# A change to a kernel

A Trainium2 kernel in raw Bass. Each change is traced through the code before it is run; then its result is given, and at the end why.

## The inputs

From the reference program:

~~~python
D_MODEL = 2048
BATCH = 1
SEQ = 256
DEPTH = 1
PLE_DIM = 256
EPS = 1e-6
GM_CHUNK = 128
GM_GROUP_DIM = 128
GM_GROUPS = D_MODEL // 256
GM_WIDTH = GM_GROUPS * GM_GROUP_DIM
DN_HEAD_DIM = 128
DN_HEADS = D_MODEL // DN_HEAD_DIM
DN_WIDTH = DN_HEADS * DN_HEAD_DIM
DN_CONV = 4
DN_CHUNK = 64
D_FF = ((-(-(8 * D_MODEL) // 3) + 255) // 256) * 256
IN_SIZES = (2 * GM_WIDTH, 3 * DN_WIDTH, DN_WIDTH, DN_HEADS, DN_HEADS, 2 * D_MODEL)
IN_WIDTH = sum(IN_SIZES)
IN_SPLIT_POINTS = tuple(int(c) for c in np.cumsum(IN_SIZES)[:-1])
kernel_name = "hybrid_gmlp_gated_deltanet_block"
~~~

The reference program's inputs, by name, type and shape:

~~~text
x: float32 [1, 256, 2048]
p: float32 [1, 1, 256, 256]
norm_mix: float32 [1, 2048]
w_in: float32 [1, 2048, 14368]
gm_v_norm: float32 [1, 1024]
gm_w_s: float32 [1, 8, 128, 128]
gm_b_s: float32 [1, 8, 128]
dn_conv_w: float32 [1, 4, 6144]
dn_a_log: float32 [1, 16]
dn_dt_bias: float32 [1, 16]
dn_out_norm: float32 [1, 128]
w_branch_a: float32 [1, 1024, 2048]
w_branch_b: float32 [1, 2048, 2048]
w_out: float32 [1, 2048, 2048]
norm_ffn: float32 [1, 2048]
w_gate_up: float32 [1, 2048, 11264]
w_down: float32 [1, 5632, 2048]
ple_norm: float32 [1, 2048]
w_ple_gate: float32 [1, 2048, 2048]
w_ple_proj: float32 [1, 256, 2048]
norm_final: float32 [2048]
~~~

## The kernel

This version passes the check below. Parts that the changes do not touch are left out, as marked.

~~~python
import numpy as np
import concourse.bass as bass
from concourse import mybir
F32 = mybir.dt.float32
F32R = mybir.dt.float32r
ACT = mybir.ActivationFunctionType
ALU = mybir.AluOpType
ds = bass.ds
P = 128
SEQ = 256
D = 2048
TILES = SEQ // P
# ... lines 13 to 38 left out
FB = FF // COLS
# ... lines 40 to 44 left out
B11, B12, B21, B22, T1, T3, T2, T4 = range(8)
FORM_OF = {"a": B11, "b": T1, "c": B21, "d": B22, "e": T3, "g": T2, "h": T4}
PART_A, PART_B = 6, 5
FFN_ORDER = "a0b0c0d0e0gh0111111"
PAIRS = {**{f"ffn{i}": FFN_ORDER for i in range(1, PART_A)},
         "down_a0": "0000a0b0c0d0eg1ha1b1cd1hg1e111", "down_a1": "a0b0c0d0e0g0h0a0b1c1d1h1g1e111",
         **{f"ffn{i}": FFN_ORDER for i in range(PART_A, PART_A + PART_B)},
         "down_b0": "0000a0c0bd1h1egac1bd1h1ge1"}
PAIR_NAMES = list(PAIRS)
def pairs_of(names):
    return [(name, 1, len(PAIRS[name]), (1, 1)) for name in names]
PLAN = [("v", 1, 2 * HWIDE, (1, 1)), ("qkvz", NGROUPS, GH, (4, 4)), ("u", 1, 4 * HID, (2, 2)),
        ("mix", MB, MIX, (2, 2)), ("out", 1, MB * HWIDE, (2, 2)), ("ffn0", 1, 2 * HWIDE, (1, 1)),
        *pairs_of(PAIR_NAMES), ("down_b1", 1, 4 * PART_B, (1, 1)),
        ("proj", 1, 4, (1, 1)), ("ple", 1, 3 * HWIDE + 2 * HID, (3, 2))]
H0, PER, U0 = {}, {}, {}
_h, _u = 0, [0, 0]
for _name, _n, _per, _uses in PLAN:
    H0[_name], PER[_name], U0[_name] = _h, _per, (tuple(_u), _uses)
    _h += _n * _per
    _u = [_u[0] + _n * _uses[0], _u[1] + _n * _uses[1]]
TOTAL = _h
RAW_FROM = H0["ffn0"]
UNIT, PLACE, RAW, FORM, PLAIN, PAIR_UNITS = {}, [], {}, {}, {}, {}
for _name, _order in PAIRS.items():
    _counts, PAIR_UNITS[_name] = {"0": 0, "1": 0}, []
    for _n, _c in enumerate(_order):
        _h = H0[_name] + _n
        if _c in FORM_OF:
            if not PLACE or len(PLACE[-1]) == len(FORM_OF):
                PAIR_UNITS[_name].append(len(PLACE))
                PLACE.append({})
            _form = FORM_OF[_c]
            PLACE[-1][_form] = _h
            UNIT[_h] = (_form, len(PLACE) - 1)
        else:
            PLAIN[_h] = (int(_c), _counts[_c])
            _counts[_c] += 1
# ... lines 83 to 91 stand in the diff
S_EVENT = {**{(f"ffn{i}", 0): 0 for i in range(1, PART_A)}, ("down_a0", 0): 1, ("down_a1", 0): 1, ("down_a0", 1): 2, ("down_a1", 1): 2,
           **{(f"ffn{i}", 0): 3 for i in range(PART_A, PART_A + PART_B)}, ("down_b0", 0): 4, ("down_b0", 1): 5}
def raw_of(h):
    return RAW[h] if isinstance(h, int) and h >= RAW_FROM else h
def form_of(r):
    return FORM[r] if isinstance(r, int) and r >= RAW_FROM else r
def pair_end(name, block):
    order = PAIRS[name]
    return H0[name] + max(n for n, c in enumerate(order) if c == str(block) or UNIT.get(H0[name] + n, (None,))[0] in ((B21, T4), (B22,))[block])
E0, L0 = {}, {}
_e, _l = 0, 0
for _name, _n, _low in (("qkvz", 8 * NGROUPS, 7 * NGROUPS), ("u", 4, 4)):
    E0[_name], L0[_name] = _e, _l
    _e, _l = _e + _n, _l + _low
def half_of(phase, i, n):
    return H0[phase] + PER[phase] * i + n
def use_of(phase, i, buf, n):
    base, per = U0[phase]
    return base[buf] + per[buf] * i + n
def build(nc, win, wba, wa, wb, wo, wgu, wd, wpg, wpp, xT_d, xk_d, pT_d, cols_d, hv_d, gmw_d, gmb_d, fin_d, out_d):
    scratch_m = nc.dram_tensor("inv_in", (8, 4, 32, 32), F32, kind="Internal").ap()
    scratch_g = nc.dram_tensor("gate_rows", (HEADS, SEQ), F32, kind="Internal").ap()
    scratch_x = nc.dram_tensor("inv_out", (8, 4, 8, 4, 32), F32, kind="Internal").ap()
    cursor = [(nc.sbuf_base + 63) // 64 * 64]
    def at(name, shape, dt, offset=None):
        size = int(np.prod(shape[1:])) * 4
        if offset is None:
            offset = cursor[0]
            cursor[0] += (size + 31) // 32 * 32
        return nc.alloc_sbuf_tensor_at(name, shape, dt, offset=offset)
    def sem(name):
        return nc.alloc_semaphore(name)
# ... lines 124 to 177 left out
    fx = shared("fx", [P, 4 * PART_A, 2, SEQ], F32R, 0)
    fhi, flo = fx[:, :, 0], fx[:, :, 1]
    slots = [shared(f"unit{n}", [P, HALF_K, COLS], F32, 48 + 4 * n) for n in range(6)]
    unit = {B11: slots[0], B12: slots[1], T1: slots[1], B21: slots[2], T4: slots[2], B22: slots[3], T3: slots[4], T2: slots[5]}
# ... lines 182 to 214 left out
    gate_sum = wide_t[0]
    up_sum = {i: wide_t[2 - i % 2] for i in range(FB // 2)}
# ... lines 217 to 229 left out
    hi_done, lo_done, half_used = sem("hi_done"), sem("lo_done"), sem("half_used")
# ... lines 231 to 236 left out
    sq_added, sq_summed, mean_inv, r_done = sem("sq_added"), sem("sq_summed"), sem("mean_inv"), sem("r_done")
    x0_sq, x0_hi, x0_lo = sem("x0_sq"), sem("x0_hi"), sem("x0_lo")
    ba_out, rcol_out, rcol_done = sem("ba_out"), sem("rcol_out"), sem("rcol_done")
    ba_dve, ba_act, tok_T, tok_done = sem("ba_dve"), sem("ba_act"), sem("tok_T"), sem("tok_done")
    tok_eg = sem("tok_eg")
    low_taken, part_summed, pw_low = sem("low_taken"), sem("part_summed"), sem("pw_low")
    pre_done, conv_mac, conv_done, conv_silu = sem("pre_done"), sem("conv_mac"), sem("conv_done"), sem("conv_silu")
    convv_silu = sem("convv_silu")
    qk_sq, g_stored, g_first_in, g_in = sem("qk_sq"), sem("g_stored"), sem("g_first_in"), sem("g_in")
    q_meaned, k_turned, k_summed, k_rooted, v_weighed, k_kept = (sem("q_meaned"), sem("k_turned"), sem("k_summed"), sem("k_rooted"),
                                                                 sem("v_weighed"), sem("k_kept"))
    diff_done, decay_done, qdec_done = sem("diff_done"), sem("decay_done"), sem("qdec_done")
    gram_m_out, gram_q_out, negm_done, qkT_done = sem("gram_m_out"), sem("gram_q_out"), sem("negm_done"), sem("qkT_done")
    vT_out, k_scaled, v_scaled = sem("vT_out"), sem("k_scaled"), sem("v_scaled")
    m_stored, m_in, x_inv, x_stored, invT_placed, inv_zero = (sem("m_stored"), sem("m_in"), sem("x_inv"), sem("x_stored"),
                                                           sem("invT_placed"), sem("inv_zero"))
    exp_done, q_folded, q_summed = sem("exp_done"), sem("q_folded"), sem("q_summed")
    fold_made = sem("fold_made")
    merge_out, merge_act, merge_dve = sem("merge_out"), sem("merge_act"), sem("merge_dve")
    delta_out, delta_act, delta_dve = sem("delta_out"), sem("delta_act"), sem("delta_dve")
    o_mean, o_root, o_turned, ps_free = sem("o_mean"), sem("o_root"), sem("o_turned"), sem("ps_free")
    o_squared, o_scaled, diagT_in, eye_made, diag_turned = sem("o_squared"), sem("o_scaled"), sem("diagT_in"), sem("eye_made"), sem("diag_turned")
    gm_masked, v_gelu, v_mean, v_root, v_normed = sem("gm_masked"), sem("v_gelu"), sem("v_mean"), sem("v_root"), sem("v_normed")
    u_scaled, u_gelu, sv_out, sv_biased, ya_dve, ya_hi, ya_lo = (sem("u_scaled"), sem("u_gelu"), sem("sv_out"), sem("sv_biased"),
                                                               sem("ya_dve"), sem("ya_hi"), sem("ya_lo"))
    z_silu, yb_hi, yb_lo = sem("z_silu"), sem("yb_hi"), sem("yb_lo")
    gate_sig, mix_prod, mix_turned, mix_hi, mix_lo = sem("gate_sig"), sem("mix_prod"), sem("mix_turned"), sem("mix_hi"), sem("mix_lo")
    res = {k: sem(k) for k in ("x", "turned", "sq", "added", "hi", "lo")}
    ff_silu, ff_prod, ff_turned, ff_hi, ff_lo = sem("ff_silu"), sem("ff_prod"), sem("ff_turned"), sem("ff_hi"), sem("ff_lo")
    p_in, p_hi, p_lo, pw_done = sem("p_in"), sem("p_hi"), sem("p_lo"), sem("pw_done")
# ... lines 267 to 274 stand in the diff
    out_dve, out_act, stored = sem("out_dve"), sem("out_act"), sem("stored")
    first_in, first_hi = sem("first_in"), sem("first_hi")
    UNITS = ((0, WIDE), (WIDE, WIDE), (2 * WIDE, WIDE), (3 * WIDE, COLS), (3 * WIDE + COLS, COLS))
    OUT_ACT, OUT_DVE, OUT_LAST = slice(0, 896), slice(896, 1792), slice(1792, D)
    def out_rows(m, part):
        return out_d[m * P:(m + 1) * P, part]
    def load_half(sp, src, row, h, n):
        if not (isinstance(h, int) and h < RING):
            sp.wait_ge(lo_done, form_of(raw_of(h) - RING) + 1)
        s = (raw_of(h) if isinstance(h, int) else n) % RING
        sp.dma_start(raw[:, s], src[ds(row, P), :].rearrange("p (k n) -> p k n", k=HALF_K)).then_inc(raw_in[s], 16)
    def unit_of(name, u):
        kt = 4 * u
        if name.startswith("ffn"):
            return ax, kt, 0, name
        return fx, kt, 1 - u, name
    def unit_row(name, u, b):
        k_half = 2 * u + (b in (B21, B22))
        second = b in (B12, B22)
        if name.startswith("ffn"):
            return wgu, ((int(name[3:]) + second * (FB // 2)) * HWIDE + k_half) * P
        part, pair = name[5], int(name[6])
        return wd, ((2 * pair + second) * HFFW + (2 * PART_A if part == "b" else 0) + k_half) * P
    def load_unit(sp, name, u, b):
        k = PAIR_UNITS[name][u]
        if k > 0:
            sp.wait_ge(lo_done, PLACE[k - 1][{B11: T1, B12: T1, B21: T4, B22: B22}[b]] + 1)
            if b in (B12, B22):
                sp.wait_ge(t_made, 2 * k)
        w, row = unit_row(name, u, b)
        sp.dma_start(unit[b][:], w[row:row + P, :].rearrange("p (k n) -> p k n", k=HALF_K)).then_inc(unit_in[b], 16)
    def load_x(eng, c):
        eng.dma_start(xT[:, X_PARTS[c]], xT_d[:, X_PARTS[c]]).then_inc(x_in[c], 16)
    def split_hi(act, phase, i, n):
        h, s = half_of(phase, i, n + LEAD), (H0[phase] + n + LEAD) % RING
        if isinstance(h, int):
            if h >= TOTAL:
                return
            s = h % RING
        if isinstance(h, int) and h in UNIT:
            b, k = UNIT[h]
# ... lines 316 to 326 stand in the diff
            nc.scalar.activation(whi[:, s], unit[b][:], ACT.Copy).then_inc(hi_done, 1)
            return
        if isinstance(h, int):
            src = raw_of(h) % RING
            act.wait_ge(raw_in[src], 16 * (raw_of(h) // RING + 1))
        else:
            src = s
            act.wait_ge(raw_in[src], i * (16 * PER[phase] // RING) + 16 * (H0[phase] // RING + (n + LEAD) // RING + 1))
        if not (isinstance(h, int) and h < RING):
            act.wait_ge(half_used, h - RING + 1)
        nc.scalar.activation(whi[:, s], raw[:, src], ACT.Copy).then_inc(hi_done, 1)
    def split_lo(dve, phase, i, n):
        h, s = half_of(phase, i, n + LEAD), (H0[phase] + n + LEAD) % RING
        if isinstance(h, int):
            if h >= TOTAL:
                return
            s = h % RING
        dve.wait_ge(hi_done, h + 1)
        if isinstance(h, int) and h in UNIT:
            src = unit[UNIT[h][0]][:]
        else:
            src = raw[:, raw_of(h) % RING if isinstance(h, int) else s]
        nc.vector.tensor_tensor(wlo[:, s], src, whi[:, s].bitcast(F32), ALU.subtract).then_inc(lo_done, 1)
    whi_w = whi[:].rearrange("p s (k a) n -> p s k (a n)", k=WIDE_K)
    wlo_w = wlo[:].rearrange("p s (k a) n -> p s k (a n)", k=WIDE_K)
    def times_high(o, s, kt, m, x, k, begin, end):
        return nc.tensor.matmul(o, whi[:, s, kt, m * P:(m + 1) * P], x[:, k].rearrange("p q n -> p (q n)"), start=begin, stop=end,
                                skip_group_check=True)
    def times_low(o, s, kt, m, x, k, begin, end):
        return nc.tensor.matmul(o[:, 0:SEQ], wlo[:, s, kt, m * P:(m + 1) * P], x[:, k, 0], start=begin, stop=end,
                                skip_group_check=True)
    def use_half(pe, phase, i, n, buf, first, last, h, x, rows=False, into=acc):
        s = half_of(phase, i, n) % RING if isinstance(i, int) else (H0[phase] + n) % RING
        if rows:
# ... lines 361 to 370 left out
            pe.wait_ge(lo_done, half_of(phase, i, n) + 1)
# ... lines 372 to 375 left out
        else:
# ... lines 377 to 382 left out
            def low(begin, end):
                pe.wait_ge(lo_done, half_of(phase, i, n) + 1)
# ... lines 385 to 417 left out
    with nc.Block() as block:
        @block.sync
        def _(sp):
# ... lines 421 to 450 left out
            for name in PAIR_NAMES:
                for u, k in enumerate(PAIR_UNITS[name]):
                    for b in (B12, B22, B11, B21):
                        last_use = PLACE[k - 1][{B11: T1, B12: T1, B21: T4, B22: B22}[b]] if k else H0["ffn0"] + 2
                        frees.setdefault(last_use, []).append((name, u, b))
            def load_units(before):
                for h in sorted(x for x in frees if x <= before):
# ... lines 458 to 464 left out
            def load_pair(name):
                for h in range(H0[name], H0[name] + PER[name]):
                    if h in PLAIN:
                        block, n = PLAIN[h]
                        w, row = unit_row(name, len(PAIR_UNITS[name]), B12 if block else B11)
# ... lines 470 to 472 left out
            for n in range(PER["down_b1"]):
                load_plain(H0["down_b1"] + n, wd, ((2 + n // (2 * PART_B)) * HFFW + 2 * PART_A + n % (2 * PART_B)) * P)
# ... lines 475 to 484 left out
        def _(pool):
# ... lines 486 to 545 left out
                load_rows(pool, d + 1, g_in)
                pool.wait_ge(delta_out, 5 * d + 3)
                keep_k(2 * d + 3)
                square_o(d)
            v0 += (NGROUPS - 1) * INV_STEPS
            invert(NGROUPS - 1, v0)
            v0 += INV_STEPS
            pool.wait_ge(conv_done, 12 * NGROUPS)
            chain(g.memset(eye, 0.0), v0 + 1)
            g.affine_select(out=eye, in_=eye, compare_op=ALU.not_equal, fill=1.0, base=0,
                            pattern=[[-1, P]], channel_multiplier=1).then_inc(eye_again, 1)
            pool.wait_ge(vT_out, NGROUPS)
            pool.dma_start(gmw[:], gmw_d).then_inc(gm_in, 16)
            pool.wait_ge(k_scaled, NGROUPS)
            pool.wait_ge(q_summed, 2 * NGROUPS)
            square_o(NGROUPS - 1)
            pool.wait_ge(delta_out, 5 * NGROUPS - 1)
            pool.dma_start(gmb[:].rearrange("p g n -> p (g n)"), gmb_d.to_broadcast([P, GM])).then_inc(gm_bias_in, 16)
            pool.wait_ge(gm_in, 16)
            g.affine_select(out=gmw[:], in_=gmw[:], compare_op=ALU.is_ge, fill=0.0, base=0,
                            pattern=[[0, GMT], [1, P]], channel_multiplier=-1).then_inc(gm_masked, 1)
            pool.wait_ge(sv_out, 1)
            pool.dma_start(xtok, xk_d).then_inc(x_again, 16)
            def residual(n):
                pool.wait_ge(sq_summed, n + 1)
                g.memset(sqsum[:], 0.0).then_inc(res["added"], 1)
                pool.wait_ge(res["added"], 9 * n + 1)
                for q in range(MB):
                    pool.wait_ge(res["sq"], MB * n + q + 1)
                    for a in range(2):
# ... lines 576 to 590 stand in the diff
            pool.wait_ge(half_used, H0["proj"])
            pool.dma_start(gfin[:], fin_d.to_broadcast([P, D])).then_inc(fin_in, 16)
            pool.wait_ge(fin_in, 16)
            for u, (c, w) in enumerate(UNITS[:-1]):
                for m in range(TILES):
                    pool.wait_ge(ple_sq, 2 * u + m + 1)
                    x = xtok[:, m, c:c + w]
                    g.tensor_tensor(x, x, gfin[:, c:c + w], ALU.mult).then_inc(ple_gain, 1)
        @block.tensor
        def _(pe):
            mm = nc.tensor.matmul
            def gemm(phase, i, n0, halves, buf, use, x, rows=False, after=None, h0=0):
                acc_free(pe, phase, i, buf, use)
                for n in range(halves):
                    use_half(pe, phase, i, n0 + n, buf, n == 0, n == halves - 1, h0 + n, x, rows)
                    if after and n in after:
                        after[n]()
            def sum_squares(n):
                for k in range(2):
                    last = mm(psf[0][:, 0:SEQ], ones[:], sqsum[:, k], start=(k == 0), stop=(k == 1))
                last.then_inc(sq_summed, 1)
            def beta_a():
                pe.wait_ge(inv_zero, 1)
                pe.wait_ge(wba_split, 2)
                for k in range(KD):
                    last = mm(ps[1][0:112, 0], wsp[:, k], ax[:, k].rearrange("p q n -> p (q n)"), start=(k == 0), stop=(k == KD - 1))
                last.then_inc(ba_out, 1)
            def r_columns():
                pe.wait_ge(r_done, 1)
                for m in range(TILES):
# ... lines 621 to 757 left out
            def stages(d, g, n0, width):
# ... lines 759 to 772 left out
            def group(g, d):
                for p in range(8):
                    after = {n: (lambda fs: lambda: [f() for f in fs])(fs) for n, fs in stages(d, g, p * HID, HID).items()}
# ... lines 776 to 795 left out
            def last_steps(n0, width):
                return {n: (lambda fs: lambda: [f() for f in fs])(fs) for n, fs in stages(NGROUPS - 1, None, n0, width).items()}
# ... lines 798 to 821 left out
            def turn_x(n, q):
# ... lines 823 to 827 left out
                last.then_inc(res["turned"], 1)
# ... lines 829 to 838 left out
            def turn_f(i):
                pe.wait_ge(ff_prod, i + 1)
                pe.wait_ge(ps_free, NGROUPS + 1 + MB + i)
                for x in range(8):
                    last = nc.tensor.transpose(psq[0][:, x], up_sum[i][:, x % 2, x // 2 * P:(x // 2 + 1) * P], eye)
# ... lines 844 to 859 left out
            def one_product(h, out, x, begin, end=True):
# ... lines 861 to 865 left out
                pe.wait_ge(lo_done, h + 1)
# ... lines 867 to 873 left out
            def form(name, h):
                b, k = UNIT[h]
                u = PAIR_UNITS[name].index(k)
                x, kt, slot, _ = unit_of(name, u)
                if b == T1:
                    pe.wait_ge(s_split, 2 * (S_EVENT[name, u] + 1))
                if b == B22 and u == 0:
                    acc_free(pe, name, 0, 1, 0)
                out, left = {B11: (ps[0][:, 0], a_block(x, kt, 0)), B21: (acc[0][:, 0], a_block(x, kt + 2, 0)),
                             B22: (acc[1][:, 0], s_form(slot, 3)), T1: (ps[1][:, 0], s_form(slot, 0)), T2: (ps[0][:, 1], s_form(slot, 1)),
                             T3: (ps[1][:, 1], s_form(slot, 2)), T4: (acc[0][:, 1], a_block(x, kt + 2, 1))}[b]
                one_product(h, out, left, u == 0 and b not in (B21, T4), u == len(PAIR_UNITS[name]) - 1 and b in (B11, T1, T2, T3))
            def pair(name, after={}, free_from=None):
                for n in range(PER[name]):
                    h = H0[name] + n
                    if h in PLAIN:
                        block, c = PLAIN[h]
                        if c == 0 and block == 0:
                            acc_free(pe, name, 0, 0, 0)
                        x = unit_of(name, 0)[0]
                        first = c == 0 and (True if block == 0 else (1,))
                        use_half(pe, name, 0, n, block, first, False, 2 * len(PAIR_UNITS[name]) + c, x, rows=True)
                    else:
                        if h == PLACE[PAIR_UNITS[name][0]][B11]:
                            pe.wait_ge(ps_free, free_from)
                            j = PAIR_NAMES.index(name)
                            if j:
                                pe.wait_ge(u_made, U_BASE[name])
                        form(name, h)
                    if n in after:
                        after[n]()
# ... lines 905 to 911 left out
            for i in range(1, PART_A):
                pair(f"ffn{i}", {13: turn_late(f"ffn{i}", i - 1)}, f_turned(i - 1))
            pe.wait_ge(ff_lo, PART_A - 1)
            pair("down_a0", {2: lambda: turn_f(PART_A - 1), 19: operand_ready(ff_lo, PART_A)}, f_turned(PART_A))
            pair("down_a1", {}, f_turned(PART_A))
            for i in range(PART_A, FB // 2):
                pair(f"ffn{i}", {13: turn_late(f"ffn{i}", i - 1)} if i > PART_A else {}, f_turned(max(i - 1, PART_A)))
            pe.wait_ge(ff_lo, FB // 2 - 1)
            pair("down_b0", {2: lambda: turn_f(FB // 2 - 1), 3: operand_ready(ff_lo, FB // 2)}, f_turned(FB // 2))
            gemm("down_b1", 0, 0, 2 * PART_B, 0, 0, fx, rows=True, after={2: lambda: turn_x(1, 0), 5: lambda: turn_x(1, 1)})
            gemm("down_b1", 0, 2 * PART_B, 2 * PART_B, 1, 0, fx, rows=True, after={1: lambda: turn_x(1, 2)})
# ... lines 923 to 939 left out
            for n in range(HID):
                pe.wait_ge(lo_done, half_of("ple", 0, n0 + n) + 1)
# ... lines 942 to 946 left out
            for m in range(TILES):
                for n in range(HID):
                    pe.wait_ge(lo_done, half_of("ple", 0, n0 + n) + 1)
# ... lines 950 to 952 left out
        def _(act):
# ... lines 954 to 1231 left out
            def x_high(n, q, gain):
                act.wait_ge(res["turned"], MB * n + q + 1)
# ... lines 1234 to 1249 left out
            def f_high(i):
                act.wait_ge(ff_turned, i + 1)
                f(fhi[:, 4 * (i % PART_A):4 * (i % PART_A) + 4], psv[0], ACT.Copy).then_inc(ff_hi, 1)
            def gate_silu(i, src):
                for m in range(TILES):
                    f(gate_sum[:, m], src[:, m], ACT.Silu, scale=rcol[:, m:m + 1]).then_inc(ff_silu, 1)
            def sums_high(event, slot, free=None):
                def stage():
                    if free is not None:
                        act.wait_ge(half_used, free + 1)
                    act.wait_ge(s_summed, 7 * event + 7)
                    f(sx[slot][:, :, 0], xsums[:], ACT.Copy).then_inc(s_split, 1)
# ... lines 1262 to 1276 left out
            def copy_p1(name, products):
                def stage():
                    act.wait_ge(half_used, PLACE[PAIR_UNITS[name][-1]][B11] + 1)
                    act.wait_ge(ff_prod, products)
                    act.wait_ge(res["x"], X_DONE[name])
                    f(gate_sum[:, 0], ps[0][:, 0], ACT.Copy).then_inc(p1_copied, 1)
                return stage
            def silu_sum(i):
                def stage():
                    act.wait_ge(sum_full, 2 * i - 1)
                    gate_silu(i, gate_sum)
# ... lines 1288 to 1290 left out
            def pair(name, stages):
                for n in range(PER[name]):
                    split_hi(act, name, 0, n)
                    for stage in stages.get(n, ()):
                        stage()
            def ffn(i, turned, extra={}):
                pair(f"ffn{i}", {3: (copy_p1(f"ffn{i}", i),), 14: ((turned_high(i - 1),) if turned else ()) + (silu_sum(i),), **extra})
# ... lines 1298 to 1302 left out
            pair("down_a0", {3: (turned_high(PART_A - 1),), 9: (sums_high(2, 0, PLACE[PAIR_UNITS["ffn5"][0]][T2]),),
                             19: (copy_p1("down_a0", PART_A),)})
            pair("down_a1", {17: (copy_p1("down_a1", PART_A),), 27: (sums_high(3, 0, PLACE[PAIR_UNITS["down_a1"][1]][T3]),)})
            ffn(6, False)
            ffn(7, True)
            ffn(8, True, {17: (sums_high(4, 1, PLACE[PAIR_UNITS["down_a1"][0]][T2]),)})
            ffn(9, True)
            ffn(10, True)
            pair("down_b0", {3: (turned_high(FB // 2 - 1),), 9: (sums_high(5, 0, PLACE[PAIR_UNITS["ffn10"][0]][T2]),),
                             18: (copy_p1("down_b0", FB // 2),)})
# ... lines 1313 to 1371 left out
        def _(dve):
# ... lines 1373 to 1414 left out
            def convolve(c, p, g, pair):
                dve.wait_ge(pre_done, 6 * g + 2 * p + pair + 1)
                if c == 1 and not (isinstance(g, int) and g == 0):
                    dve.wait_ge(k_kept, g)
                for tap in range(4):
                    for n in range(2):
                        h = 2 * pair + n
# ... lines 1422 to 1426 left out
                        else:
                            dve.wait_ge(conv_mac, 36 * g + 12 * p + 6 * pair + 2 * (tap - 1) + n + 1)
# ... lines 1429 to 1717 left out
            def f_low(i):
                dve.wait_ge(ff_hi, i + 1)
                four = slice(4 * (i % PART_A), 4 * (i % PART_A) + 4)
# ... lines 1721 to 1723 left out
            def sum_inputs(x, k, event):
                def stage():
                    e = 7 * event
                    hi, lo = x[:, :, 0].bitcast(F32), x[:, :, 1].bitcast(F32)
                    a, b = slice(0, P), slice(P, SEQ)
                    second = slice(k + WIDE_K, k + 2 * WIDE_K)
                    if event:
                        dve.wait_ge(s_split, 2 * event)
                    v.tensor_tensor(xhalf[:], hi[:, k:k + WIDE_K], lo[:, k:k + WIDE_K], ALU.add).then_inc(s_summed, 1)
                    dve.wait_ge(s_summed, e + 1)
                    v.tensor_tensor(xsums[:, 0], xhalf[:, :, b], hi[:, second, b], ALU.subtract).then_inc(s_summed, 1)
                    v.tensor_tensor(xsums[:, 2], xhalf[:, :, a], xhalf[:, :, b], ALU.subtract).then_inc(s_summed, 1)
                    dve.wait_ge(s_summed, e + 2)
                    v.tensor_tensor(xsums[:, 0], xsums[:, 0], lo[:, second, b], ALU.subtract).then_inc(s_summed, 1)
                    dve.wait_ge(s_summed, e + 4)
                    v.tensor_tensor(xsums[:, 1], xsums[:, 0], xhalf[:, :, a], ALU.subtract).then_inc(s_summed, 1)
                    dve.wait_ge(s_summed, e + 5)
                    v.tensor_tensor(xsums[:, 3], hi[:, second, a], xsums[:, 1], ALU.add).then_inc(s_summed, 1)
                    dve.wait_ge(s_summed, e + 6)
                    v.tensor_tensor(xsums[:, 3], lo[:, second, a], xsums[:, 3], ALU.add).then_inc(s_summed, 1)
                return stage
            def sums_low(event, slot):
                def stage():
                    dve.wait_ge(s_split, 2 * event + 1)
                    v.tensor_tensor(sx[slot][:, :, 1], xsums[:], sx[slot][:, :, 0].bitcast(F32), ALU.subtract).then_inc(s_split, 1)
                return stage
            def sum_t3(k):
                def stage():
                    dve.wait_ge(unit_in[B12], 16 * (k + 1))
                    dve.wait_ge(unit_in[B22], 16 * (k + 1))
                    if k:
                        dve.wait_ge(lo_done, PLACE[k - 1][T3] + 1)
                    v.tensor_tensor(unit[T3][:], unit[B12][:], unit[B22][:], ALU.add).then_inc(t_made, 1)
                return stage
            def sum_t1(k):
# ... lines 1759 to 1778 stand in the diff
            for n in range(2 * HWIDE):
                split_lo(dve, "ffn0", 0, n)
                if n == 0:
                    x_low(0, MB - 1, C_FFN)
                if n == 5:
                    mean_columns(0)
                if n == 7:
                    sum_inputs(ax, 0, 0)()
                if n == 9:
# ... lines 1788 to 1793 stand in the diff
            dve.wait_ge(ff_silu, 2)
            dve.wait_ge(r_done, 2)
            for m in range(TILES):
                x = v.scalar_tensor_tensor(up_sum[0][:, m], acc[1][:, m], rcol[:, m:m + 1], gate_sum[:, m], ALU.mult, ALU.mult)
            x.then_inc(ff_prod, 1)
            dve.wait_ge(ff_prod, 1)
            dve.sem_inc(acc_read[1], 1)
            def up_add(i):
                def stage():
                    up = up_sum[i]
                    dve.wait_ge(half_used, pair_end(f"ffn{i}", 1) + 1)
                    v.tensor_tensor(up, acc[1][:], up, ALU.add).then_inc(sum_full, 1)
                    dve.wait_ge(sum_full, 2 * i)
                    dve.sem_inc(acc_read[1], 1)
                return stage
            def product(i):
                def stage():
                    dve.wait_ge(ff_silu, 2 * i + 2)
                    for m in range(TILES):
                        x = v.scalar_tensor_tensor(up_sum[i][:, m], up_sum[i][:, m], rcol[:, m:m + 1], gate_sum[:, m], ALU.mult, ALU.mult)
                    x.then_inc(ff_prod, 1)
                return stage
            def lower_sums(name, up, turned):
                def stage():
                    j = PAIR_NAMES.index(name)
                    dve.wait_ge(half_used, max(PLACE[PAIR_UNITS[name][-1]][b] for b in (T2, T3)) + 1)
                    dve.wait_ge(p1_copied, j + 1)
                    dve.wait_ge(res["x"], X_DONE[name])
                    dve.wait_ge(ff_turned, turned)
                    v.tensor_tensor(up[:, 0], ps[0][:, 1], gate_sum[:, 0], ALU.add).then_inc(u_made, 1)
                    dve.wait_ge(u_made, U_BASE[name] + 1)
                    v.tensor_tensor(gate_sum[:, 1], ps[1][:, 1], up[:, 0], ALU.add).then_inc(u_made, 1)
                return stage
            def upper_sums(name, up):
                def stage():
                    dve.wait_ge(u_made, U_BASE[name] + 2)
                    v.tensor_tensor(up[:, 1], ps[1][:, 0], gate_sum[:, 1], ALU.subtract).then_inc(u_made, 1)
                    v.tensor_tensor(up[:, 0], ps[1][:, 0], up[:, 0], ALU.subtract).then_inc(u_made, 1)
                return stage
            def gate_add(i):
                def stage():
                    dve.wait_ge(half_used, pair_end(f"ffn{i}", 0) + 1)
                    dve.wait_ge(u_made, U_BASE[f"ffn{i}"] + 3)
                    v.tensor_tensor(gate_sum, acc[0][:], gate_sum, ALU.add).then_inc(sum_full, 1)
                    dve.wait_ge(sum_full, 2 * i - 1)
                    dve.sem_inc(acc_read[0], 1)
                return stage
            def turned_low(i):
                return lambda: f_low(i)
            def add_acc(name, half, b):
                def stage():
                    count = 2 * [x for x in PAIR_NAMES if x.startswith("down")].index(name) + half + 1
                    dve.wait_ge(half_used, pair_end(name, half) + 1)
                    x = xtok[:, :, WIDE * b:WIDE * (b + 1)]
                    v.tensor_tensor(x, acc[half][:], x, ALU.add).then_inc(acc_added, 1)
                    dve.wait_ge(acc_added, count)
                    dve.sem_inc(acc_read[half], 1)
                return stage
            def add_sums(name, half, sums, b):
                def stage():
                    dve.wait_ge(u_made, U_BASE[name] + (2, 4)[half])
                    x = xtok[:, :, WIDE * b:WIDE * (b + 1)]
                    v.tensor_tensor(x, x, sums, ALU.add).then_inc(res["x"], 1)
                return stage
            def pair(name, stages):
                for n in range(PER[name]):
                    split_lo(dve, name, 0, n)
                    for stage in stages.get(n, ()):
# ... lines 1862 to 1869 stand in the diff
            def finish_f(i):
                return (up_add(i),), (product(i),)
            down_up = up_sum[0]
            ffn(1, ((), ()), True)
            ffn(2, finish_f(1), True)
            ffn(3, finish_f(2), True, {16: (sum_inputs(fx, 0, 1),), 17: (sums_low(1, 1),)})
# ... lines 1876 to 1888 stand in the diff
            ffn(8, finish_f(7), True, {16: (sum_inputs(fx, 0, 4),), 17: (sums_low(4, 1),)})
# ... lines 1890 to 1896 stand in the diff
                split_lo(dve, "down_b1", 0, n)
                if n == 0:
                    upper_sums("down_b0", down_up)()
                    add_sums("down_b0", 0, gate_sum, 0)()
                if n == 1:
                    add_acc("down_b0", 1, 1)()
                    add_sums("down_b0", 1, down_up, 1)()
                if n == 3:
                    x_low(1, 0, C_PLE)
                if n == 6:
                    x_low(1, 1, C_PLE)
                if n == 8:
                    dve.wait_ge(p_hi, 1)
                    v.tensor_tensor(plo, praw[:], phi.bitcast(F32), ALU.subtract).then_inc(p_lo, 1)
                if n == 2 * PART_B - 1:
                    add_block("down_b1", n + 1, 0, 2, 2 * MB + 3)
                if n == 2 * PART_B + 2:
                    x_low(1, 2, C_PLE)
            add_block("down_b1", 4 * PART_B, 1, 3, 3 * MB)
            for n in range(PER["proj"]):
                split("proj", 0, n, n + 1)
                acc_full(dve, "proj", 0, n + 1)
                v.tensor_copy(pw[:, 1, WIDE * n:WIDE * (n + 1)], (ps if n > 1 else acc)[n % 2][:, 1]).then_inc(pw_done, 1)
                if n < 2:
                    dve.wait_ge(pw_done, n + 1)
                    dve.wait_ge(pw_low, n + 1)
                    dve.sem_inc(acc_read[n], 1)
            def ple_add(u, m):
                c, w = UNITS[u]
# ... lines 1926 to 2005 left out
~~~

## The check

Each version is built for the chip and then run in the instruction-level simulator with its race detector on. The run must end, and the outputs must be finite and agree with the reference within bounds. A version can fail by a data race, a semaphore race, a deadlock, NaN or inf, wrong values, a read of memory that it has not written, or a refusal by the build. The simulator fills memory that was never written with NaN and refuses most reads of bytes that still belong to an earlier tile. The race detector takes semaphore waits and drains, with what follows from them, as order. Queue order serves between TensorE's matmuls and transposes, except in the row-tile case below; on another engine it does not order a compute instruction's write after an earlier compute instruction's read, whatever the distance. It also counts as data races, when nothing orders them, two engines on one PSUM bank and 32-partition quadrant, reads included; two matmuls from different row tiles of one tiling mode into one bank and quadrant; and two Pool instructions in which different Q7 cores both read or both write the same 16 partitions, the cores being counted from each operand's start partition. A wait on an engine's compute instruction covers its earlier compute instructions. Most reads of SBUF or PSUM bytes last written under another tensor's name are refused, padding included.

## Change 1, to the kernel above

~~~diff
--- before.py
+++ after.py
@@ -83,9 +83,6 @@
 for _r, _h in enumerate([h for h in range(RAW_FROM, TOTAL) if h not in UNIT]):
     RAW[_h], FORM[RAW_FROM + _r] = RAW_FROM + _r, _h
 N_UNITS = len(PLACE)
-T_HERE_UNITS = [units[1] for units in PAIR_UNITS.values() if len(units) > 1]
-T_HERE = [sum(x < k for x in T_HERE_UNITS) for k in range(N_UNITS + 1)]
-T1_DMA = [k - T_HERE[k] for k in range(N_UNITS + 1)]
 U_BASE = {name: 4 * j for j, name in enumerate(PAIR_NAMES)}
 X_DONE = {name: MB * (1 + (name != "down_a0" and PAIR_NAMES.index(name) > PART_A - 1)) for name in PAIR_NAMES}
 X_DONE["down_a1"] = MB + 2
@@ -267,8 +264,7 @@
     ple_tile, ple_sig, ple_prod, ple_x, ple_sq, ple_gain = (sem("ple_tile"), sem("ple_sig"), sem("ple_prod"), sem("ple_x"),
                                                           sem("ple_sq"), sem("ple_gain"))
     unit_in = [sem(f"unit_in{n}") for n in range(4)]
-    t_here = sem("t_here")
-    t1_added, t4_added, t_made, s_summed, s_split = (sem("t1_added"), sem("t4_added"), sem("t_made"), sem("s_summed"), sem("s_split"))
+    t1_made, t4_made, t_made, s_summed, s_split = (sem("t1_made"), sem("t4_made"), sem("t_made"), sem("s_summed"), sem("s_split"))
     p1_copied, u_made, sum_full, acc_added = sem("p1_copied"), sem("u_made"), sem("sum_full"), sem("acc_added")
     eye_again, fin_in = sem("eye_again"), sem("fin_in")
     fin_part, fin_inv, fin_root = sem("fin_part"), sem("fin_inv"), sem("fin_root")
@@ -316,11 +312,9 @@
             if b < T1:
                 act.wait_ge(unit_in[b], 16 * (k + 1))
             elif b == T1:
-                act.wait_ge(t1_added, 16 * T1_DMA[k + 1])
-                act.wait_ge(t_here, 2 * T_HERE[k] + (k in T_HERE_UNITS))
+                act.wait_ge(t1_made, k + 1)
             elif b == T4:
-                act.wait_ge(t4_added, 16 * T1_DMA[k + 1])
-                act.wait_ge(t_here, 2 * T_HERE[k + 1])
+                act.wait_ge(t4_made, k + 1)
             else:
                 act.wait_ge(t_made, 2 * k + (1 if b == T3 else 2))
             act.wait_ge(half_used, h - RING + 1)
@@ -576,15 +570,6 @@
                         g.tensor_tensor(sqsum[:], sqsum[:], piece(t[1], a), ALU.add).then_inc(res["added"], 1)
                         pool.wait_ge(res["added"], 9 * n + 2 * q + a + 2)
             residual(0)
-            for k in range(N_UNITS):
-                if k in T_HERE_UNITS:
-                    continue
-                pool.wait_ge(unit_in[B11], 16 * (k + 1))
-                pool.wait_ge(t_made, 2 * k + 1)
-                pool.dma_start(unit[T1][:], unit[B11][:], accum_op=ALU.add).then_inc(t1_added, 16)
-                pool.wait_ge(lo_done, PLACE[k][B21] + 1)
-                pool.wait_ge(t_made, 2 * k + 2)
-                pool.dma_start(unit[T4][:], unit[T2][:], accum_op=ALU.add).then_inc(t4_added, 16)
             pool.wait_ge(lo_done, PLACE[N_UNITS - 1][T2] + 1)
             pool.dma_start(praw[:], pT_d).then_inc(p_in, 16)
             residual(1)
@@ -1759,20 +1744,19 @@
                 def stage():
                     dve.wait_ge(unit_in[B11], 16 * (k + 1))
                     dve.wait_ge(t_made, 2 * k + 1)
-                    v.tensor_tensor(unit[T1][:], unit[B12][:], unit[B11][:], ALU.add).then_inc(t_here, 1)
+                    v.tensor_tensor(unit[T1][:], unit[B12][:], unit[B11][:], ALU.add).then_inc(t1_made, 1)
                 return stage
             def sum_t4(k):
                 def stage():
                     dve.wait_ge(lo_done, PLACE[k][B21] + 1)
                     dve.wait_ge(t_made, 2 * k + 2)
-                    v.tensor_tensor(unit[T4][:], unit[B21][:], unit[T2][:], ALU.add).then_inc(t_here, 1)
+                    v.tensor_tensor(unit[T4][:], unit[B21][:], unit[T2][:], ALU.add).then_inc(t4_made, 1)
                 return stage
             def sum_t2(k):
                 def stage():
-                    dve.wait_ge(t1_added, 16 * T1_DMA[k + 1])
-                    dve.wait_ge(t_here, 2 * T_HERE[k] + (k in T_HERE_UNITS))
+                    dve.wait_ge(t1_made, k + 1)
                     if k:
-                        dve.wait_ge(t4_added, 16 * T1_DMA[k])
+                        dve.wait_ge(t4_made, k)
                         dve.wait_ge(lo_done, PLACE[k - 1][T2] + 1)
                     v.tensor_tensor(unit[T2][:], unit[T1][:], unit[B22][:], ALU.add).then_inc(t_made, 1)
                 return stage
@@ -1788,6 +1772,8 @@
                     sums_low(0, 0)()
                 if n == 11:
                     sum_t3(0)()
+                if n == 13:
+                    sum_t1(0)()
                 if n == 15:
                     sum_t2(0)()
             acc_full(dve, "ffn0", 0, 2 * HWIDE)
@@ -1862,8 +1848,8 @@
                         stage()
             def ffn(i, before, turned, extra={}):
                 name, k = f"ffn{i}", PAIR_UNITS[f"ffn{i}"][0]
-                stages = {0: before[0], 1: before[1], 11: (lower_sums(name, up_sum[i], i - 1),), 12: (upper_sums(name, up_sum[i]),),
-                          13: (gate_add(i),), 14: (sum_t3(k + 1),), 15: (turned_low(i - 1),) if turned else (), 18: (sum_t2(k + 1),)}
+                stages = {0: before[0], 1: before[1], 4: (sum_t4(k),), 11: (lower_sums(name, up_sum[i], i - 1),), 12: (upper_sums(name, up_sum[i]),),
+                          13: (gate_add(i),), 14: (sum_t3(k + 1),), 15: (turned_low(i - 1),) if turned else (), 16: (sum_t1(k + 1),), 18: (sum_t2(k + 1),)}
                 for n, more in extra.items():
                     stages[n] = stages.get(n, ()) + more
                 pair(name, stages)
@@ -1876,13 +1862,13 @@
             ffn(4, finish_f(3), True)
             ffn(5, finish_f(4), True)
             k = PAIR_UNITS["down_a0"][0]
-            pair("down_a0", {0: (up_add(5),), 1: (product(5),), 3: (turned_low(5),), 7: (sum_inputs(fx, 4, 2),), 9: (sums_low(2, 0),),
+            pair("down_a0", {0: (up_add(5),), 1: (product(5),), 3: (turned_low(5),), 6: (sum_t4(k),), 7: (sum_inputs(fx, 4, 2),), 9: (sums_low(2, 0),),
                              11: (sum_t3(k + 1), sum_t1(k + 1)), 14: (sum_t2(k + 1),), 18: (sum_t4(k + 1),),
-                             24: (add_acc("down_a0", 0, 0), sum_t3(k + 2)), 27: (lower_sums("down_a0", down_up, PART_A),),
+                             24: (add_acc("down_a0", 0, 0), sum_t3(k + 2)), 26: (sum_t1(k + 2),), 27: (lower_sums("down_a0", down_up, PART_A),),
                              28: (upper_sums("down_a0", down_up),), 29: (add_sums("down_a0", 0, gate_sum, 0),)})
-            pair("down_a1", {0: (add_acc("down_a0", 1, 1),), 1: (sum_t2(k + 2),), 3: (add_sums("down_a0", 1, down_up, 1),),
+            pair("down_a1", {0: (add_acc("down_a0", 1, 1),), 1: (sum_t2(k + 2),), 2: (sum_t4(k + 2),), 3: (add_sums("down_a0", 1, down_up, 1),),
                              7: (sum_t3(k + 3),), 9: (sum_t1(k + 3),), 10: (sum_t2(k + 3),), 12: (sum_inputs(ax, 0, 3),), 17: (sum_t4(k + 3),),
-                             23: (add_acc("down_a1", 0, 2),), 24: (sum_t3(k + 4),), 27: (lower_sums("down_a1", down_up, PART_A),),
+                             23: (add_acc("down_a1", 0, 2),), 24: (sum_t3(k + 4),), 26: (sum_t1(k + 4),), 27: (lower_sums("down_a1", down_up, PART_A),),
                              28: (sums_low(3, 0), upper_sums("down_a1", down_up)), 29: (add_sums("down_a1", 0, gate_sum, 2),)})
             ffn(6, ((add_acc("down_a1", 1, 3),), (sum_t2(k + 4),)), False, {3: (add_sums("down_a1", 1, down_up, 3),)})
             ffn(7, finish_f(6), True)
@@ -1890,7 +1876,7 @@
             ffn(9, finish_f(8), True)
             ffn(10, finish_f(9), True)
             k = PAIR_UNITS["down_b0"][0]
-            pair("down_b0", {0: (up_add(10),), 1: (product(10),), 3: (turned_low(10),), 7: (sum_inputs(fx, 4, 5),), 9: (sums_low(5, 0),),
+            pair("down_b0", {0: (up_add(10),), 1: (product(10),), 3: (turned_low(10),), 5: (sum_t4(k),), 7: (sum_inputs(fx, 4, 5),), 9: (sums_low(5, 0),),
                              11: (sum_t3(k + 1), sum_t1(k + 1)), 13: (sum_t2(k + 1),), 16: (sum_t4(k + 1),),
                              22: (add_acc("down_b0", 0, 0),), 25: (lower_sums("down_b0", down_up, FB // 2),)})
             for n in range(PER["down_b1"]):
~~~

### Trace

1. Diff in order.
 - Header: drops T_HERE_UNITS, T_HERE, T1_DMA.
 - Semaphores: t_here, t1_added, t4_added go; t1_made, t4_made come.
 - split_hi: T1 waits t1_made >= k+1, T4 waits t4_made >= k+1.
 - Pool: the loop of accumulating DMAs into unit[T1] (slots[1]) and unit[T4] (slots[2]) goes.
 - DVE: sum_t1/sum_t4 increment the new names; sum_t2 waits on them.
 - ffn0 gets sum_t1(0) at 13. ffn(i) gets sum_t4(k) at 4 and sum_t1(k+1) at 16.
 - down_a0 gets sum_t4(k) at 6 and sum_t1(k+2) at 26. down_a1 gets sum_t4(k+2) at 2 and sum_t1(k+4) at 26. down_b0 gets sum_t4(k) at 5.

2. Unit numbers. Each ffn order holds one unit; down_a0, down_a1 and down_b0 hold two each. So ffn1..5 are 0..4, down_a0 is 5,6, down_a1 is 7,8, ffn6..10 are 9..13, down_b0 is 14,15. N_UNITS = 16, and the old T_HERE_UNITS was [6, 8, 15].

3. Is each sum made once and in order? sum_t1: ffn0 gives 0; ffn1..5 give 1..5; down_a0 gives 6 (stage 11) and 7 (26); down_a1, where k is still 5, gives 8 (9) and 9 (26); ffn6..10 give 10..14; down_b0 gives 15 (11). That is 0..15. sum_t4: ffn1..5 give 0..4; down_a0 gives 5 (6) and 6 (18); down_a1 gives 7 (2) and 8 (17); ffn6..10 give 9..13; down_b0 gives 14 (5) and 15 (16). Also 0..15. Value k+1 therefore means exactly sum k, and DVE is the only incrementer, by 1.

4. The value of LEAD is in left-out lines, but kept calls bound it. split_lo at stage n handles half n+LEAD. In down_a0 the second c is at 20 and the second h at 23, and the kept sum_t4(k+1) is at 18 and waits on DVE's own lo_done for B21. So 20-LEAD <= 18 gives LEAD >= 2. T4's split_lo needs that sum first, so 23-LEAD > 18 gives LEAD <= 4. down_b0 (h at 21, sum at 16) also gives LEAD <= 4.

5. Does a new sum_t4 wait for a B21 low half that DVE has not issued?
 - ffn: c at 4, sum at 4; fine for any LEAD >= 0.
 - down_a0: c at 8, sum at 6; needs LEAD >= 2, which holds.
 - down_a1: c at 4, sum at 2; again LEAD >= 2.
 - down_b0: c at 6, sum at 5; LEAD >= 1.
 No self-block.

6. Does a sum come after the split_lo that needs it, through hi_done?
 - T1(0) is ffn1 index 2, that is ffn0 stage 18-LEAD >= 14; sum at 13.
 - ffn: T1(k+1) at 21-LEAD >= 17; sum at 16. That is one stage clear at LEAD = 4.
 - down_a0 and down_a1: next T1 at 32-LEAD >= 28; sums at 26.
 - T4: ffn 11-LEAD >= 7 against 4; down_a0 15-LEAD >= 11 against 6; down_a1 12-LEAD >= 8 against 2; down_b0 11-LEAD >= 7 against 5.
 All are in time.

7. The t_made waits. t_made rises t3(k) to 2k+1 and t2(k) to 2k+2. sum_t1(7) at down_a0 26 wants 15: sum_t3(7) at 24 gives it. sum_t1(k+1) at ffn 16 follows sum_t3(k+1) at 14. sum_t4(0) at ffn1 stage 4 wants 2: sum_t2(0) at ffn0 15. sum_t4(7) at down_a1 2 wants 16: sum_t2(7) at stage 1. sum_t4(9) at ffn6 4 follows sum_t2(9) at 1. sum_t4(14) at down_b0 5 follows sum_t2(14) at ffn10 18. The sources are always earlier on DVE.

8. sum_t2(k) wants t1_made k+1 and t4_made k. sum_t2(5) in ffn5 at 18: sum_t1(5) at 16, sum_t4(4) at 4. sum_t2(6) at down_a0 14: sum_t1(6) at 11, sum_t4(5) at 6. sum_t2(7) at down_a1 1: t4_made 7 from sum_t4(6). sum_t2(8) at 10: sum_t4(7) at 2. sum_t2(9): sum_t4(8) at 17. sum_t2(15) at 13: sum_t4(14) at 5. All are satisfied.

9. Can DVE now hang on unit_in[B11]? B11(k+1) is loaded after lo_done of T1(k). In `frees`, that key holds B12 then B11, and B22(k) has a later index in every order (2<6; 6<10, 18<21; 2<6, 16<20; 8<9, 18<19). Sorted issue thus puts B11 ahead of B22, for which sum_t3 already waits. For unit 0 the list is B12, B22, B11, B21 without a lo_done wait. The exact SP trigger points are left out, but B11's place ahead follows from the sort. No cycle appears.

10. Races on slots[1]. sum_t1(k) overwrites B12, which sum_t3(k) read. DVE queue order does not cover write after read, but `dve.wait_ge(t_made, 2 * k + 1)` does. B12's arrival was awaited in sum_t3. Readers of T1 are ACT (t1_made), split_lo (through hi_done) and sum_t2 (t1_made). The next B12 load waits lo_done of T1(k) and t_made 2(k+1), covering sum_t2(k). The next B11 load waits lo_done of T1(k), which follows hi, which follows t1_made, so sum_t1's read of slots[0] is over.

11. Races on slots[2] and slots[5]. sum_t4(k) writes over B21 after lo_done of B21(k), and that chain includes ACT's read and the load's arrival. Its T2 input is awaited by t_made 2k+2. Next T2 write: `dve.wait_ge(t4_made, k)` orders it after sum_t4's read. Next B21 load: lo_done of T4(k) follows t4_made k+1. Closed.

12. The removed Pool waits were unit_in[B11], t_made, lo_done of B21. What follows is praw's DMA, whose address is left out, behind lo_done of T2(15) (index 23). That wait covers earlier DVE work: sum_t4(15) at stage 16 precedes stage 23-LEAD >= 19. It implies more progress than the dropped waits. residual(1) has its own sq_summed and res waits.

13. Names and legality. sum_t1 and sum_t4 are defined before the ffn0 loop. Stage keys do not collide: ffn adds 4 and 16; extras at 16 in ffn3 and ffn8 append through `stages.get(n, ()) + more`. Operands are fp32 SBUF over all 128 partitions, so both inputs start in one quadrant as the Trainium skill's VectorE page asks. In-place output matches its input exactly, and the sum is the same fp32 addition. One semaphore fewer is used.

14. Weighing. Nothing found fails. The riskiest access is sum_t1's in-place write over B12, closed by `dve.wait_ge(t_made, 2 * k + 1)`; one of the tightest places is ffn stage 16, closed by the LEAD bound in step 4. The forecast is a pass, with leftover risk in the lines left out.

Verdict before the run: it passes the check (chance of passing: 93 in 100).

### Result

The version passed the check. It also gave the right result on a Trainium2 chip.

## Why change 1 passed

A near version deadlocked:

~~~text
DeadlockException: Deadlock detected!
simulate(): machine quiescent with 42 timeline(s) still parked — deadlock:
  core 0 I-12016: parked on SemWait { wait: SyncWait { sync_type: semaphore, id: 236, ant_name: Some("t1_made"), wait_mode: sem_ge_imm, wait_value: Some(8), wait_reg: None }, receive_overhead_ns: 4 }
  core 0 I-1319: parked on SemWait { wait: SyncWait { sync_type: semaphore, id: 105, ant_name: Some("lo_done"), wait_mode: sem_ge_imm, wait_value: Some(448), wait_reg: None }, receive_overhead_ns: 0 }
[cut]
~~~

From that version to this one:

~~~diff
--- before.py
+++ after.py
@@ -1865,10 +1865,10 @@
             pair("down_a0", {0: (up_add(5),), 1: (product(5),), 3: (turned_low(5),), 6: (sum_t4(k),), 7: (sum_inputs(fx, 4, 2),), 9: (sums_low(2, 0),),
                              11: (sum_t3(k + 1), sum_t1(k + 1)), 14: (sum_t2(k + 1),), 18: (sum_t4(k + 1),),
-                             24: (add_acc("down_a0", 0, 0), sum_t3(k + 2)), 27: (lower_sums("down_a0", down_up, PART_A),),
-                             28: (upper_sums("down_a0", down_up),), 29: (add_sums("down_a0", 0, gate_sum, 0), sum_t1(k + 2))})
+                             24: (add_acc("down_a0", 0, 0), sum_t3(k + 2)), 26: (sum_t1(k + 2),), 27: (lower_sums("down_a0", down_up, PART_A),),
+                             28: (upper_sums("down_a0", down_up),), 29: (add_sums("down_a0", 0, gate_sum, 0),)})
             pair("down_a1", {0: (add_acc("down_a0", 1, 1),), 1: (sum_t2(k + 2),), 2: (sum_t4(k + 2),), 3: (add_sums("down_a0", 1, down_up, 1),),
                              7: (sum_t3(k + 3),), 9: (sum_t1(k + 3),), 10: (sum_t2(k + 3),), 12: (sum_inputs(ax, 0, 3),), 17: (sum_t4(k + 3),),
-                             23: (add_acc("down_a1", 0, 2),), 24: (sum_t3(k + 4),), 27: (lower_sums("down_a1", down_up, PART_A),),
-                             28: (sums_low(3, 0), upper_sums("down_a1", down_up)), 29: (add_sums("down_a1", 0, gate_sum, 2), sum_t1(k + 4))})
+                             23: (add_acc("down_a1", 0, 2),), 24: (sum_t3(k + 4),), 26: (sum_t1(k + 4),), 27: (lower_sums("down_a1", down_up, PART_A),),
+                             28: (sums_low(3, 0), upper_sums("down_a1", down_up)), 29: (add_sums("down_a1", 0, gate_sum, 2),)})
             ffn(6, ((add_acc("down_a1", 1, 3),), (sum_t2(k + 4),)), False, {3: (add_sums("down_a1", 1, down_up, 3),)})
             ffn(7, finish_f(6), True)
~~~

The easiest place to break is the program order of each sum on DVE. `pair` calls `split_lo(dve, name, 0, n)` before the stages of n, and that call handles half n + LEAD and waits on `hi_done`. For a T1 half, ACT raises `hi_done` only after `act.wait_ge(t1_made, k + 1)`. So `sum_t1` must stand at an earlier stage than the `split_lo` of its T1.

T1 of unit 7 is index 2 of down_a1, and down_a0 has 30 halves, so its `split_lo` runs at down_a0 stage 32 - LEAD. Other kept calls bound LEAD to 2 to 4, so that is stage 28 at the earliest. `26: (sum_t1(k + 2),)` comes first.

The near version had that sum at 29. Its message shows a wait for `t1_made` of 8, which is k = 7. Among the printed waits, sum_t2(7) asks the same value but comes after sum_t1(7) on DVE, so I-12016 is very likely ACT's `split_hi`. DVE then waits in `split_lo` for ACT while the sum stands behind it. This needs LEAD of 3 or 4. The `sum_t1(k + 4)` at 29 in down_a1 had the same fault, not reached in that run. The rule comes from the code. I-1319, waiting for `lo_done` of 448, is likely downstream.

The trace in hindsight. The forecast was right. Step 6 decided it: it puts every new sum before the `split_lo` that needs it, down_a0 and down_a1 at 32 - LEAD >= 28 against 26. That is the hang of the near version, whose sum at 29 is too late once LEAD is 3 or 4. Steps 10 and 11 close the slot reuse with `t_made`, `t4_made` and `lo_done`.

Step 4 bounded LEAD from printed calls because its value is left out. The near run excludes 2 and leaves 3 or 4. Step 6's 18 - LEAD for ffn0 takes 16 halves, a length not printed. Step 9 leaves the exact load trigger points unseen, and step 12 the address of `praw`; the passing run shows no hang or race from either.

To carry over. When a sum moves onto the engine whose look-ahead split also waits for it through another engine, compare the sum's stage with the consuming half's index minus the lead, carried across the boundary into the next pair, and remember that the split is issued before the stages of the same trip.
